# A change to a kernel

A Trainium2 kernel in Tile. Each change is traced through the code before it is run; then its result is given, and at the end why.

## The inputs

From the reference program:

~~~python
D_MODEL = 1024
BATCH = 1
SEQ = 512
DEPTH = 2
CHUNK = 64
N_A_LAYERS = DEPTH // 2
N_B_LAYERS = DEPTH - N_A_LAYERS
MIX_WIDTH = D_MODEL
MEM_TOKENS = 256
MEM_HEADS = 4
MEM_WIDTH = D_MODEL // 4
MEM_HEAD_DIM = MEM_WIDTH // MEM_HEADS
A_WIDTH = MIX_WIDTH - MEM_WIDTH
A_HEADS = 4
A_HEAD_DIM = A_WIDTH // A_HEADS
A_CONV = 4
B_HEAD_DIM = 64
B_HEADS = A_WIDTH // B_HEAD_DIM
B_WIDTH = B_HEADS * B_HEAD_DIM
BAND_CHUNKS = 9
BAND = BAND_CHUNKS * CHUNK
KV_PAD = BAND - CHUNK
MAX_REL = 128
REL_SIZE = MAX_REL + CHUNK
D_FF = ((8 * D_MODEL // 3 + 127) // 128) * 128
FFN_CONV = 3
A_IN = 4 * A_WIDTH + 2 * A_HEADS + MEM_WIDTH
B_IN = B_WIDTH + MEM_WIDTH
EPS = 1e-6
kernel_name = "yoco_mlstm_chunkband_memxattn_convffn"
_drawn_inputs = setup_inputs
def setup_inputs(seed: int = 0) -> dict:
    key = jax.random.key(seed)
    ks = jax.random.split(key, 24)
    f32 = jnp.float32
    def nrm(k, shape, scale):
        return jax.random.normal(k, shape, f32) * scale
    gate_b = jnp.concatenate([
        nrm(ks[5], (N_A_LAYERS, A_HEADS), 0.1),
        jnp.linspace(3.0, 6.0, A_HEADS, dtype=f32)[None, :] + nrm(ks[6], (N_A_LAYERS, A_HEADS), 0.1),
    ], axis=-1)
    return {
        "x": nrm(ks[0], (BATCH, SEQ, D_MODEL), 1.0),
        "mem": nrm(ks[1], (BATCH, MEM_TOKENS, D_MODEL), 1.0),
        "norm_mix_g": 1.0 + nrm(ks[2], (DEPTH, D_MODEL), 0.1),
        "norm_ffn_g": 1.0 + nrm(ks[3], (DEPTH, D_MODEL), 0.1),
        "a_w_in": nrm(ks[4], (N_A_LAYERS, D_MODEL, A_IN), D_MODEL ** -0.5),
        "a_gate_b": gate_b,
        "a_conv_w": nrm(ks[7], (N_A_LAYERS, A_CONV, 2 * A_WIDTH), A_CONV ** -0.5),
        "a_conv_b": nrm(ks[8], (N_A_LAYERS, 2 * A_WIDTH), 0.02),
        "a_head_g": 1.0 + nrm(ks[9], (N_A_LAYERS, A_WIDTH), 0.1),
        "a_w_out": nrm(ks[10], (N_A_LAYERS, MIX_WIDTH, D_MODEL), MIX_WIDTH ** -0.5),
        "kv_norm_g": 1.0 + nrm(ks[11], (D_MODEL,), 0.1),
        "w_kv": nrm(ks[12], (D_MODEL, 2 * B_WIDTH), D_MODEL ** -0.5),
        "b_w_in": nrm(ks[13], (N_B_LAYERS, D_MODEL, B_IN), D_MODEL ** -0.5),
        "b_rel_bias": nrm(ks[14], (N_B_LAYERS, B_HEADS, REL_SIZE), 0.5),
        "b_w_out": nrm(ks[15], (N_B_LAYERS, MIX_WIDTH, D_MODEL), MIX_WIDTH ** -0.5),
        "mem_w_kv": nrm(ks[16], (DEPTH, D_MODEL, 2 * MEM_WIDTH), D_MODEL ** -0.5),
        "ffn_w_up": nrm(ks[17], (DEPTH, D_MODEL, 2 * D_FF), D_MODEL ** -0.5),
        "ffn_conv_w": nrm(ks[18], (DEPTH, FFN_CONV, D_FF), FFN_CONV ** -0.5),
        "ffn_conv_b": nrm(ks[19], (DEPTH, D_FF), 0.02),
        "ffn_w_down": nrm(ks[20], (DEPTH, D_FF, D_MODEL), D_FF ** -0.5),
        "final_g": 1.0 + nrm(ks[21], (D_MODEL,), 0.1),
    }
def setup_inputs(seed=0):
    import zlib
    import numpy as np
    out = dict(_drawn_inputs(seed))
    spreads = {}
    factors = {'a_conv_b': 7.497, 'kv_norm_g': 2.909, 'ffn_conv_b': 4.31}
    for name, (base, spread) in spreads.items():
        noise = np.random.default_rng([zlib.crc32(name.encode()), seed]).standard_normal(out[name].shape)
        drawn = base * np.exp(spread * noise) if base else spread * noise
        out[name] = __import__('jax').numpy.asarray(drawn.astype(out[name].dtype))
    for name, factor in factors.items():
        out[name] = (out[name] * factor).astype(out[name].dtype)
    return out
~~~

## The kernel

This version passes the check below. Parts that the changes do not touch are left out, as marked.

~~~python
from contextlib import ExitStack
from itertools import islice
import concourse.bass as bass
import concourse.tile as tile
from concourse import mybir
from concourse._compat import with_exitstack
from concourse.masks import make_identity
F32 = mybir.dt.float32
F32R = mybir.dt.float32r
I32 = mybir.dt.int32
AF = mybir.ActivationFunctionType
ALU = mybir.AluOpType
AX = mybir.AxisListType
P = 128
D = 1024
S = 512
KT = D // P
TT = S // P
MEM = 256
AW = 768
AH = 4
DH = AW // AH
BH = 12
HD = 64
DFF = 2816
RW = 640
FT = DFF // P
EPS = 1e-6
NEG = -1e30
BIG = 3e38
VECS = (
    (("gmix", 16), ("gffn", 16), ("gkv", 8), ("cw", 48), ("cb", 12), ("hg", 6)),
    (("fw0", 66), ("fb0", 22)),
    (("fw1", 66), ("fb1", 22)),
)
PLAIN, LAST, LATE = 2, 6, 8
LOADS = [(0, 2, 0, 4), (0, 2, 4, 6), (0, 2, 6, 8)]
LOADS += [(2, 4, 2 * i, 2 * i + 2) for i in range(4)]
LOADS += [(4 * g, 4 * g + 4, 2 * i, 2 * i + 2) for g in (1, 2, 3) for i in range(4)]
EARLY, BEHIND_NORM = ({4: 1, 5: 1}, {7: 1}), (1, 1)
LATE_ROW = {11: 2, 12: 3, 13: 4, 14: 5, 15: 0, 16: 1, 17: 6, 18: 7}
UNITS = {PLAIN + i: tuple((i, j) for j in range(*LOADS[i][2:])) for i in range(len(LOADS))}
H = S // 2
def f(ap):
    return ap.bitcast(F32)
@with_exitstack
def trunk(
    ctx: ExitStack,
    tc: tile.TileContext,
    x,
    mem,
    vecs,
# ... lines 53 to 64 left out
):
    nc = tc.nc
    V, A, G = nc.vector, nc.scalar, nc.gpsimd
    cpool = ctx.enter_context(tc.tile_pool(name="cpool", bufs=1))
    pool = ctx.enter_context(tc.tile_pool(name="pool", bufs=1))
    psum = ctx.enter_context(tc.tile_pool(name="psum", bufs=1, space=bass.MemoryType.PSUM))
    HALF = 16
# ... lines 72 to 74 left out
    bufs = {tag: n for tag, (n, _) in sizes.items()}
    pbufs = {"mm": 3, "sc": 3, "tr": 2}
    count = [0]
    dram = ctx.enter_context(tc.tile_pool(name="dram", bufs=1, space=bass.MemoryType.DRAM))
    def sb(tag, shape, dtype=F32):
        count[0] += 1
        return pool.tile(shape, dtype, tag=tag, name=f"{tag}{count[0]}", bufs=bufs[tag])
    def ps(tag):
        count[0] += 1
        return psum.tile([P, S], F32, tag=tag, name=f"p{tag}{count[0]}", bufs=pbufs[tag])
    for tag, (n, size) in sizes.items():
        pool.tile([P, size], F32, tag=tag, name=f"first_{tag}", bufs=n)
    smalls = [0]
    def small(n=4, dtype=F32):
        smalls[0] += 1
        i = smalls[0] % 26
        return sb("s0" if i < 6 else "s1" if i < 12 else "s2", [P, 16], dtype)[:, :n]
    ident = cpool.tile([P, P], F32, name="ident")
    make_identity(nc, ident)
    ones = cpool.tile([P, P], F32, name="ones")
    V.memset(ones, 1.0)
    onesr = cpool.tile([P, P], F32R, name="onesr")
    V.tensor_copy(onesr, ones)
    maskf = cpool.tile([P, P], F32, name="maskf")
# ... lines 99 to 103 left out
    eps = cpool.tile([P, 1], F32, name="eps")
    V.memset(eps, EPS)
    mcf = cpool.tile([P, 3, 2], F32, name="mcf")
# ... lines 107 to 112 left out
    HEADS = (slice(0, HD), slice(HD, P))
    pin = tc.keep_in_program_order
    def split(hi, lo, src, on_act=True, pinned=False):
        high = A.copy(hi, src) if on_act else V.tensor_copy(hi, src)
        low = V.tensor_tensor(out=lo, in0=src, in1=f(hi), op=ALU.subtract)
        if pinned:
            pin(high)
            pin(low)
    def load(src, a, b, extra=None):
        n = b + (extra.shape[-1] if extra is not None else 0)
        raw = sb("wr", [P, D])[:, : a * n].rearrange("p (a b) -> p a b", a=a)
        if isinstance(src, list):
            for i, one in enumerate(src):
                nc.sync.dma_start(raw[:, i, :], one)
        else:
            nc.sync.dma_start(raw[:, :, :b], src)
        if extra is not None:
            nc.sync.dma_start(raw[:, :, b:], extra)
        return raw
    turn = [0]
    def weight_tiles(a, b, block=None):
        i = turn[0] % 3 if block is None else block
        turn[0] = i + 1
        tiles = []
        for tag in ("wh", "wl"):
            t = sb(f"{tag}{i}", [P, D + HALF * (i < 2)], F32R)
            at = HALF if i < 2 and (block is None) == (tag == "wh") else 0
            tiles.append(t[:, at : at + a * b].rearrange("p (a b) -> p a b", a=a))
        return tiles
    def parts(raw, pinned=False, block=None):
        _, a, b = raw.shape
        hi, lo = weight_tiles(a, b, block)
        split(hi, lo, raw, pinned=pinned)
        return hi, lo
    def halves(raw):
        _, a, b = raw.shape
        return weight_tiles(a, b)
    def weights(*args):
        return parts(load(*args))
    def rows(w, c0, n, k0=0, k1=None):
        k1 = k1 if k1 is not None else w.shape[0] // P
        return w[k0 * P : k1 * P, c0 : c0 + n].rearrange("(k p) c -> p k c", p=P)
    def mm3(o, lh, ll, rh, rl, first, last, more=False):
        nc.tensor.matmul(o, lh, rh, start=first, stop=False, skip_group_check=more)
        nc.tensor.matmul(o, lh, rl, start=False, stop=False, skip_group_check=more)
        nc.tensor.matmul(o, ll, rh, start=False, stop=last, skip_group_check=more)
    def project(w, c0, act, tag="mm"):
        n = len(act)
        wh, wl = weights(rows(w, c0, P), n, P)
        o = ps(tag)
        for k in range(n):
            mm3(o, wh[:, k, :], wl[:, k, :], act[k][0], act[k][1], k == 0, k == n - 1)
            yield
        return o
    def run(gen):
        while True:
            try:
                next(gen)
            except StopIteration as end:
                return end.value
    def chain(*gens):
        for g in gens:
            yield from g
    def pair_of(a, b):
        first = yield from a
        second = yield from b
        return first, second
    def weave(job, filler, each, lead=0):
        due = lead
        for n in chain([0], job):
            due += each if n is None else each * n
            while due >= 1:
                due -= 1
                next(filler, None)
    def until(there, filler):
        while not there():
            next(filler)
    def rsqrt(y, v):
        n = v.shape[-1]
        yi = y.bitcast(I32)
        V.tensor_scalar(yi, v.bitcast(I32), 1, None, op0=ALU.logical_shift_right)
        V.tensor_scalar(yi, yi, -1, 0x5F3759DF, op0=ALU.mult, op1=ALU.add)
        t = small(n)
        for _ in range(3):
            V.tensor_mul(t, y, y)
            V.scalar_tensor_tensor(t, t, -0.5, v, op0=ALU.mult, op1=ALU.mult)
            V.scalar_tensor_tensor(y, t, 1.5, y, op0=ALU.add, op1=ALU.mult)
    def diagonal(c):
        cs = [small(TT, F32R) for _ in range(2)]
        split(*cs, c, on_act=False)
        dgs = []
        for c in cs:
# ... lines 205 to 213 left out
    def spread(dgs, tag):
        o = ps(tag)
        for i, dg in enumerate(dgs):
            nc.tensor.matmul(o, onesr, dg, start=i == 0, stop=i == 1)
        return o
    def logarithms():
        pin(A.preload_act_table_set("natural_log_exp_and_others"))
    class Norm:
        def __init__(self):
            self.acc = self.row = None
        def add(self, t):
            if self.acc is None:
                self.acc = sb("rb", [P, S])
                A.activation(self.acc, t, AF.Square)
            else:
                sq = sb("t", [P, S])
                A.activation(sq, t, AF.Square)
                V.tensor_add(self.acc, self.acc, sq)
        def finish(self):
            parts = [sb("t", [P, S], F32R) for _ in range(2)]
            split(*parts, self.acc)
            yield 7.4
            o = ps("sc")
            for i, part in enumerate(parts):
                nc.tensor.matmul(o, onesr, part, start=i == 0, stop=i == 1)
            v, r, t = sb("rb", [P, S]), sb("t", [P, S]), sb("t", [P, S])
            A.activation(t, o, AF.Ln, scale=1.0 / D, bias=eps)
            V.tensor_scalar(v, o, 1.0 / D, EPS, op0=ALU.mult, op1=ALU.add)
            A.activation(r, t, AF.Exp, scale=-0.5)
            A.activation(t, r, AF.Square)
            yield 4
            V.scalar_tensor_tensor(t, t, -0.5, v, op0=ALU.mult, op1=ALU.mult)
            self.row = sb("rb", [P, S])
            V.scalar_tensor_tensor(self.row, t, 1.5, r, op0=ALU.add, op1=ALU.mult)
        def scale(self, o):
            v, r, t, self.col = small(), small(), small(), small()
            V.tensor_scalar(v, o, 1.0 / D, EPS, op0=ALU.mult, op1=ALU.add)
            A.activation(t, o, AF.Ln, scale=1.0 / D, bias=eps)
            A.activation(r, t, AF.Exp, scale=-0.5)
            V.tensor_mul(t, r, r)
            V.scalar_tensor_tensor(t, t, -0.5, v, op0=ALU.mult, op1=ALU.mult)
            V.scalar_tensor_tensor(self.col, t, 1.5, r, op0=ALU.add, op1=ALU.mult)
        def diagonals(self):
            self.dg = diagonal(self.col)
        def spread(self):
            b = spread(self.dg, "sc")
            self.row = sb("rb", [P, S])
            V.tensor_copy(self.row, b)
    def scaled(t, g):
        hi, lo = sb("u", [P, S], F32R), sb("u", [P, S], F32R)
        A.activation(hi, t, AF.Copy, scale=g)
        V.scalar_tensor_tensor(lo, t, g, f(hi), op0=ALU.mult, op1=ALU.subtract)
        return hi, lo
    col = {}
    raw_vectors = {}
    def load_vectors(i, stage=None, copy=V.tensor_copy):
        n = sum(k for _, k in VECS[i])
        at = sum(k for group in VECS[:i] for _, k in group)
# ... lines 272 to 274 left out
        if stage != 0:
            tp = ps("tr")
            nc.tensor.transpose(tp[:, :n], raw_vectors[i][:n, :], ident[:n, :n])
            cols = cpool.tile([P, n], F32, name=f"cols{i}")
# ... lines 279 to 283 left out
    gateb = cpool.tile([P, 2 * AH], F32, name="gateb")
    spill = [dram.tile([P, D], F32, name=f"memkv{l}") for l in range(2)]
# ... lines 286 to 293 left out
    xr = [xw[T // 2][:, (T % 2) * D : (T % 2 + 1) * D] for T in range(TT)]
    kraw1 = [load(rows(mem_w_kv[1], 0, MEM, 4 * u, 4 * u + 4), 4, MEM) for u in range(2)]
    load_vectors(0, 0)
    for T in range(TT):
        nc.sync.dma_start(xr[T], x[T * P : (T + 1) * P, :])
    nc.sync.dma_start(gateb, bass.AP(tensor=a_gate_b.tensor, offset=a_gate_b.offset, ap=[[0, P], [1, 2 * AH]]))
    vraw1 = [load(rows(mem_w_kv[1], MEM, MEM, 4 * u, 4 * u + 4), 4, MEM) for u in range(2)]
    def key_products(os_, wh, wl, k0):
        for k in range(wh.shape[1]):
            for i, o in enumerate(os_):
                c = slice(i * P, (i + 1) * P)
                mm3(o, wh[:, k, c], wl[:, k, c], *memT[k0 + k], k0 + k == 0, k0 + k == KT - 1)
    def value_products(os_, wh, wl, k0):
        for k in range(wh.shape[1]):
            for m, o in enumerate(os_):
                lh, ll = (t[:, m * P : (m + 1) * P] for t in memT[k0 + k])
                mm3(o, lh, ll, wh[:, k, :], wl[:, k, :], k0 + k == 0, k0 + k == KT - 1)
    def value_products_by_parts(os_, wh, wl, k0):
        n = wh.shape[1]
        for part, w in ((0, wh), (1, wh), (0, wl)):
            for k in range(n):
                for m, o in enumerate(os_):
                    a = memT[k0 + k][part][:, m * P : (m + 1) * P]
                    first = k0 + k == 0 and part == 0 and w is wh
                    nc.tensor.matmul(o, a, w[:, k, :], start=first, stop=w is wl and k0 + k == KT - 1)
    kept = []
    def store():
        for o, t in kept:
            pin(G.dma_start(o, t))
        kept.clear()
    def keep(l, i, os_, copy=V.tensor_copy):
        t = sb("u", [P, S])
        for c, o in enumerate(os_):
            copy(t[:, c * MEM : (c + 1) * MEM], o)
        kept.append((spill[l][:, i * S : (i + 1) * S], t))
    def two_banks(*tags):
        return [ps(tag)[:, :MEM] for tag in tags]
    memT, xT = [], []
    norm = Norm()
    ss = small(2 * TT).rearrange("p (c t) -> p c t", c=2)
    def square(T, c, on_act):
        sq, xc, sm = sb("t", [P, S]), xr[T][:, c * S : (c + 1) * S], ss[:, c, T : T + 1]
        if on_act:
            A.activation(sq, xc, AF.Square, accum_out=sm)
        else:
            V.tensor_tensor_reduce(
                out=sq, in0=xc, in1=xc, scale=1.0, scalar=0.0, op0=ALU.mult, op1=ALU.add, accum_out=sm
            )
    def x_tile(j):
        tp = ps(("sc", "tr")[j % 2])
        for T in range(TT):
            nc.tensor.transpose(tp[:, T * P : (T + 1) * P], xr[T][:, j * P : (j + 1) * P], ident)
        xT.append(sb("fh" if j < KT // 2 else "fl", [P, S]))
        A.copy(xT[j], tp)
    acts, scaled_x = [], []
    xspill = dram.tile([KT, P, S], F32, name="xspill")
    def x_scaled(j):
        scaled_x.append(sb("t", [P, S]))
        pin(
            V.scalar_tensor_tensor(
                scaled_x[j], xT[j], col["gmix"][:, j : j + 1], norm.row, op0=ALU.mult, op1=ALU.mult
            )
        )
        acts.append((sb("u", [P, S], F32R), sb("u", [P, S], F32R)))
        A.copy(acts[j][0], scaled_x[j])
    def x_low(j):
        V.tensor_tensor(out=acts[j][1], in0=scaled_x[j], in1=f(acts[j][0]), op=ALU.subtract)
    def reload_x():
        for j in range(KT):
            xT[j] = sb("fh" if j < KT // 2 else "fl", [P, S])
            tc.keep_in_program_order(nc.sync.dma_start(xT[j], xspill[j]))
    def value_weights(hf, u):
        n = AW // 2
        ex = rows(a_w_in, 4 * AW, 2 * AH, 2 * u, 2 * u + 2) if hf else None
        return load(rows(a_w_in, 2 * AW + hf * n, n, 2 * u, 2 * u + 2), 2, n, ex)
    with tc.manual_schedule(engines={mybir.EngineType.PE, mybir.EngineType.Activation, mybir.EngineType.DVE}):
        logarithms()
        w = ps("mm")
        def warm(n):
            for _ in range(n):
                nc.tensor.matmul(w[:, :P], ones, ones, start=True, stop=True)
        def memory_rows(q, tag, ks):
            tp = ps(tag)
            for i in ks:
                for m in range(2):
                    nc.tensor.transpose(
                        tp[:, (2 * i + m) * P : (2 * i + m + 1) * P], memr[q][:, m, i * P : (i + 1) * P], ident
                    )
            return tp
        def high_low():
            return [sb("u", [P, S], F32R) for _ in range(2)]
        def step(products, os_, k, order):
            for a, b in order:
                for i, o in enumerate(os_):
                    c = slice(i * P, (i + 1) * P)
                    st, mv = kv[k][a], memT[k][b]
                    first, last = (k, (a, b)) == (0, order[0]), (k, (a, b)) == (KT - 1, order[-1])
                    if products == "keys":
                        nc.tensor.matmul(o, st[:, c], mv, start=first, stop=last)
                    else:
                        nc.tensor.matmul(o, mv[:, c], st[:, MEM:], start=first, stop=last)
# ... lines 395 to 401 left out
        def low(pair, src, c):
            V.tensor_tensor(out=pair[1][:, c], in0=src[:, c], in1=f(pair[0])[:, c], op=ALU.subtract)
        first, second = slice(0, MEM), slice(MEM, S)
# ... lines 405 to 462 left out
        V.tensor_tensor(out=vws1[1][1], in0=vraw1[1], in1=f(vws1[1][0]), op=ALU.subtract)
        x_scaled(1)
        V.tensor_tensor(out=vw[0][1], in0=raw, in1=f(vw[0][0]), op=ALU.subtract)
# ... lines 466 to 471 left out
    def head_queries(t, scale=1.0):
        qs, ls = ([sb("u", [P, S], F32R) for _ in range(2)] for _ in range(2))
        for h, r in enumerate(HEADS):
            G.memset(f(ls[h])[HEADS[1 - h], :], 0.0)
            A.activation(qs[h][r, :], t[r, :], AF.Copy, scale=scale)
            V.scalar_tensor_tensor(ls[h][r, :], t[r, :], scale, f(qs[h])[r, :], op0=ALU.mult, op1=ALU.subtract)
        for h, r in enumerate(HEADS):
            A.copy(qs[h][HEADS[1 - h], :], f(qs[h])[r, :])
        return qs, ls
    def head_keys(t):
        ks = [sb("u", [P, S], F32R) for _ in range(2)]
        for h, r in enumerate(HEADS):
            A.copy(ks[h][r, :], t[r, :])
            V.tensor_tensor(out=ks[h][HEADS[1 - h], :], in0=t[r, :], in1=f(ks[h])[r, :], op=ALU.subtract)
        return ks
    def head_scores(o, h, q, tsl, k, c, first, keys_first=False):
        for i, part in enumerate(q):
            a, b = part[h][:, tsl], k[h][:, c]
            if keys_first:
                a, b = b, a
            nc.tensor.matmul(o, a, b, start=first and i == 0, stop=i == 1)
    def load_memory_kv(l):
        raw = sb("wr", [P, D])
        nc.sync.dma_start(raw, spill[l])
        k = head_keys(raw[:, :S])
        vs = []
        for m in range(2):
            v = sb("u", [P, S], F32R).rearrange("p (h c) -> p h c", h=4)
            src = raw[:, S + m * MEM : S + (m + 1) * MEM].rearrange("p (h c) -> p h c", h=4)
            split(v[:, :, :HD], v[:, :, HD:], src)
            vs.append(v)
        return k, vs
    def values(outs):
        s, t = sb("t", [P, S]), sb("t", [P, S])
        for o, r in zip(outs, HEADS):
            A.copy(t[r, :], o[HD:, :])
            V.tensor_tensor(out=s[r, :], in0=o[:HD, :], in1=t[r, :], op=ALU.add)
        hi, lo = sb("u", [P, S], F32R), sb("u", [P, S], F32R)
        split(hi, lo, s)
        return hi, lo
    def queries(o, row):
        if row is None:
            return head_queries(o, HD**-0.5)
        q = sb("t", [P, S])
        V.scalar_tensor_tensor(q, o, HD**-0.5, row, op0=ALU.mult, op1=ALU.mult)
        return head_queries(q)
    def scores(outs, q, tsl, k, c):
        for h in range(2):
            head_scores(outs[h], h, q, tsl, k, c, True)
    def memory_attention(q, kv, hp, mixes):
# ... lines 522 to 526 left out
        def softmax(T2):
            ss = [ps("sc").rearrange("p (t m) -> p t m", t=2) for _ in range(2)]
            for i in range(2):
                T = 2 * T2 + i
                scores([s[:, i, :] for s in ss], q, slice(T * P, (T + 1) * P), k, slice(hp * MEM, (hp + 1) * MEM))
                yield
            for h in range(2):
                mx, sm = small(2), small(2)
                V.tensor_reduce(mx, ss[h], axis=AX.X, op=ALU.max, negate=True)
                e = sb("t", [P, S]).rearrange("p (t m) -> p t m", t=2)
                for i in range(2):
# ... lines 538 to 543 left out
        def transposed(T2):
            for h in range(2):
                tp = ps("tr").rearrange("p (a t c) -> p a t c", a=2, t=2)
                for i in range(2):
                    for a in range(2):
                        nc.tensor.transpose(tp[:, a, i, :], es[T2, h][:, i, a * P : (a + 1) * P], ident)
                tsl = slice(2 * T2 * P, 2 * (T2 + 1) * P)
                split(pth[h][:, :, tsl], ptl[h][:, :, tsl], tp.rearrange("p a t c -> p a (t c)"))
                yield
# ... lines 553 to 558 left out
            o2 = ps("tr")
# ... lines 560 to 565 left out
    class OutProjection:
        def __init__(self, w, mixes, *groups):
            self.w, self.mixes, self.o = w, mixes, {}
            self.groups, self.n = groups, [0] * len(groups)
        def part(self, g, *ks):
            j0, j1, tag = self.groups[g]
            if j0 not in self.o:
                self.o.update((j, ps(tag)) for j in range(j0, j1))
            cols = slice(j0 * P, j1 * P)
            wh, wl = weights([self.w[k * P : (k + 1) * P, cols] for k in ks], len(ks), (j1 - j0) * P)
            for i, k in enumerate(ks):
                self.n[g] += 1
                for j in range(j0, j1):
                    c = slice((j - j0) * P, (j - j0 + 1) * P)
                    mm3(self.o[j], wh[:, i, c], wl[:, i, c], *self.mixes[k], self.n[g] == 1, self.n[g] == KT)
                    yield
        def finish(self, mixer):
            logarithms()
            norm = mixer.norm
            for j in range(KT):
                o = self.o[j] if j in self.o else run(project(self.w, j * P, self.mixes))
                V.tensor_add(xT[j], xT[j], o)
                pin(G.dma_start(xspill[j], xT[j]))
                norm.add(xT[j])
                mixer.act.append(scaled(xT[j], mixer.gain[:, j : j + 1]))
                for _ in range(EARLY[mixer.l].get(j, 0)):
                    next(mixer.forms)
    class ChannelMixer:
        def __init__(self, l, gain, beside):
            self.l, self.act, self.norm, self.gain, self.beside = l, [], Norm(), gain, beside
            self.forms = self.block_sums()
            self.w, self.fw, self.fb = ffn_w_up[l], col[f"fw{l}"], col[f"fb{l}"]
            self.hid, self.down, self.loaded = [], {}, set()
            self.y = dram.tile([KT, P, S], F32, name=f"without_row{l}")
        def taps(self, j, acc, src):
            for c in (1, 0):
                n = 2 - c
                V.scalar_tensor_tensor(
                    acc[:, n:], src[:, : S - n], self.fw[:, c * FT + j : c * FT + j + 1], acc[:, n:],
                    op0=ALU.mult, op1=ALU.add,
                )
                yield
        def last_tap(self, j, acc, src):
            A.activation(
                acc, src, AF.Identity, scale=self.fw[:, 2 * FT + j : 2 * FT + j + 1], bias=self.fb[:, j : j + 1]
            )
        def keep(self, t):
            hi, lo = sb("u", [P, S], F32R), sb("u", [P, S], F32R)
            split(hi, lo, t)
            self.hid.append((hi, lo))
        def plain(self, j):
            gate = project(self.w, DFF + j * P, self.act)
            up = project(self.w, j * P, self.act, "sc")
            if self.norm.row is None:
                both = pair_of(gate, up)
                weave(self.norm.finish(), both, 1)
                for _ in range(BEHIND_NORM[self.l]):
                    next(self.forms)
                og, ou = yield from both
            else:
                og = yield from gate
                ou = None
            acc, src = sb("t", [P, S]), sb("t", [P, S])
            V.tensor_tensor(out=src, in0=og, in1=self.norm.row, op=ALU.mult)
            self.last_tap(j, acc, src)
            for _ in self.taps(j, acc, src):
                pass
            A.activation(acc, acc, AF.Silu)
            if ou is None:
                ou = yield from up
            V.tensor_tensor(out=acc, in0=ou, in1=acc, op=ALU.mult)
            self.keep(acc)
        def block_sums(self):
            self.sums = []
            for k in range(KT // 2):
                b1, b2 = sb("u", [P, S]), sb("u", [P, S])
                for t, i in ((b1, k), (b2, k + KT // 2)):
                    A.activation(t, xT[i], AF.Copy, scale=self.gain[:, i : i + 1])
                forms = []
                ta, tb = sb("t", [P, S]), sb("t", [P, S])
                for o, x, y in (
                    (ta[:, :H], b1[:, H:], b1[:, :H]),
                    (ta[:, H:], b2[:, H:], ta[:, :H]),
                    (tb[:, :H], b2[:, H:], b1[:, H:]),
                    (tb[:, H:], b2[:, :H], ta[:, H:]),
                ):
                    V.tensor_tensor(out=o, in0=x, in1=y, op=ALU.subtract)
                for t in (ta, tb):
                    hi, lo = sb("u", [P, S], F32R), sb("u", [P, S], F32R)
                    split(hi, lo, t)
                    forms += [(hi[:, :H], lo[:, :H]), (hi[:, H:], lo[:, H:])]
                self.sums.append(forms)
                yield
        def load_down(self, q):
            k0, k1, j0, j1 = LOADS[q]
            return load(rows(ffn_w_down[self.l], j0 * P, (j1 - j0) * P, k0, k1), k1 - k0, (j1 - j0) * P)
        def down_products(self, q, j):
            k0, k1, j0, _ = LOADS[q]
            w = self.down[q]
            o = ps("tr")
            c = slice((j - j0) * P, (j - j0 + 1) * P)
            for k in range(k0, k1):
                mm3(o, w[0][:, k - k0, c], w[1][:, k - k0, c], *self.hid[k], k == k0, k == k1 - 1)
            return q, j, o
        def add(self, q, j, o):
            k0, k1, _, _ = LOADS[q]
            t = sb(("bias", "t")[self.l], [P, S])
            A.copy(t, o)
            if k0:
                G.dma_start((self.y if k1 <= LATE else xspill)[j], t, accum_op=ALU.add)
            else:
                G.dma_start(self.y[j], t)
        def load_late(self, j):
            t = sb("bias", [P, S])
            nc.sync.dma_start(t, self.y[j])
            return t
        def late_row(self, j, t):
            V.tensor_mul(t, t, self.norm.row)
            G.dma_start(xspill[j], t, accum_op=ALU.add)
        def buffers(self):
            self.raw = sb("pt", [P, 5 * S])
            self.s = sb("pt", [P, 5 * S])
        def load_pair(self, j):
            k = (j % 2) * D
            gate = self.raw[:, k : k + D].rearrange("p (a b) -> p a b", a=KT)
            nc.sync.dma_start(gate, rows(self.w, DFF + j * P, P))
            return load(rows(self.w, j * P, P), KT, P), gate
        def products(self, o, w, act, first=False):
            n = KT // 2
            for k in range(n):
                mm3(o[:, :H], w[0][:, k], w[1][:, k], *act[k], first and k == 0, k == n - 1, True)
        def b(self, i, t):
            n = KT // 2
            return [tuple(x[:, t * H : (t + 1) * H] for x in p) for p in self.act[i * n : (i + 1) * n]]
        def t(self, i):
            return [p[i - 1] for p in self.sums]
        def later(self):
            prep, tail = Forms(self, PLAIN), None
            prep.split_up()
            prep.sums()
            prep.split_second()
            prep.sum_third()
            prep.split_sums()
            prep.sum_fourth()
            prep.split_down()
            prep.split_gate()
            with tc.manual_schedule(
                engines={mybir.EngineType.PE, mybir.EngineType.Activation, mybir.EngineType.DVE}
            ):
                for j in range(PLAIN, FT):
                    self.beside()
                    tail, prep = self.step(j, prep, Forms(self, j + 1) if j + 1 < FT else None, tail)
            for part in (
                tail.last_block, tail.scaled, tail.first_tap, tail.scaled_up,
                tail.second_tap, tail.third_tap, tail.silu, tail.gated, tail.split,
            ):
                part()
        def step(self, j, w, nxt, tail):
            def then(o, *names):
                for name in names if o is not None else ():
                    getattr(o, name)()
            def sum_products(o, r, w, i):
                self.products(r, w, self.t(i))
                A.copy(o, r[:, :H])
            new = Tail(self, j)
            late = self.load_late(LATE_ROW[j]) if j in LATE_ROW else None
            then(tail, "last_block", "scaled")
            w.split_fourth()
            then(tail, "scaled_up")
            r1, r2, new.r3 = ps("mm"), ps("mm"), ps("sc")
            new.up, new.u3, new.pre = sb("t", [P, S]), sb("t", [P, S]), sb("t", [P, S])
            self.products(r1, w.a11, self.b(0, 0), True)
            A.copy(new.up[:, :H], r1[:, :H])
            then(tail, "first_tap", "second_tap", "third_tap")
            self.products(r2, w.a12, self.b(1, 0), True)
            if j == PLAIN:
                w.down_products(0, 2)
            V.tensor_tensor(out=new.up[:, :H], in0=new.up[:, :H], in1=r2[:, :H], op=ALU.add)
            sum_products(new.up[:, H:], r1, w.s2, 2)
            then(tail, "silu")
            then(nxt, "sums")
            self.products(new.r3, w.s1, self.t(1), True)
            then(tail, "gated")
            then(nxt, "split_second", "sum_third")
            sum_products(new.u3[:, :H], r1, w.s3, 3)
            then(tail, "split")
            then(nxt, "split_up")
            V.tensor_tensor(out=new.pre[:, H:], in0=new.u3[:, :H], in1=new.r3[:, :H], op=ALU.add)
            if j > PLAIN:
                w.down_products(0, 2)
            then(nxt, "split_sums", "sum_fourth")
            w.add_down(0)
            then(nxt, "split_gate")
            w.add_down(1)
            then(nxt, "split_down")
            sum_products(new.pre[:, :H], r1, w.a22, 4)
            w.down_products(2, 4)
            self.products(new.r3, w.s4, self.b(1, 1))
            w.add_down(2)
            w.add_down(3)
            if late is not None:
                self.late_row(LATE_ROW[j], late)
            return new, nxt
    class Forms:
        def __init__(self, mixer, j):
            self.mixer = mixer
            self.units = UNITS.get(j, ())
            self.up, self.gate = mixer.load_pair(j)
            self.o = []
            self.raw_down = {q: mixer.load_down(q) for q, _ in dict(self.units).items() if q not in mixer.loaded}
            mixer.loaded.update(self.raw_down)
            self.s13 = mixer.s[:, :D].rearrange("p (a b) -> p a b", a=KT)
            self.s24 = mixer.s[:, D : 2 * D].rearrange("p (a b) -> p a b", a=KT)
        def halves(self, t):
            n = KT // 2
            return t[:, :n], t[:, n:]
        def form(self, src):
            hi, lo = (sb(tag, [P, S], F32R).rearrange("p (a b) -> p a b", a=KT // 2) for tag in ("fh", "fl"))
            split(hi, lo, src)
            return hi, lo
        def sub(self, o, x, y, op=ALU.subtract):
            V.tensor_tensor(out=o, in0=x, in1=y, op=op)
        def sums(self):
            a21, a22 = self.halves(self.gate)
            s1, s2 = self.halves(self.s13)[0], self.halves(self.s24)[0]
            self.sub(s1, a21, a22, ALU.add)
            self.sub(s2, s1, self.halves(self.up)[0])
        def split_second(self):
            self.s2 = self.form(self.halves(self.s24)[0])
        def sum_third(self):
            self.sub(self.halves(self.s13)[1], self.halves(self.up)[0], self.halves(self.gate)[0])
        def split_up(self):
            self.a11, self.a12 = zip(*(self.halves(t) for t in parts(self.up, block=0)))
        def split_sums(self):
            self.s1, self.s3 = zip(*(self.halves(t) for t in parts(self.s13, block=1)))
        def sum_fourth(self):
            s2, s4 = self.halves(self.s24)
            self.sub(s4, self.halves(self.up)[1], s2)
        def split_down(self):
            for q, raw in self.raw_down.items():
                self.mixer.down[q] = parts(raw)
        def split_gate(self):
            self.a22 = self.form(self.halves(self.gate)[1])
        def split_fourth(self):
            self.s4 = self.form(self.halves(self.s24)[1])
        def down_products(self, a, b):
            self.o += [self.mixer.down_products(*u) for u in self.units[a:b]]
        def add_down(self, i):
            if i < len(self.units):
                self.mixer.add(*self.o[i])
    class Tail:
        def __init__(self, mixer, j):
            self.mixer, self.j = mixer, j
        def last_block(self):
            c = self.up[:, H:]
            V.tensor_tensor(out=c, in0=c, in1=self.r3[:, :H], op=ALU.add)
        def scaled(self):
            V.tensor_mul(self.pre, self.pre, self.mixer.norm.row)
        def scaled_up(self):
            if self.j >= LATE:
                V.tensor_mul(self.up, self.up, self.mixer.norm.row)
        def first_tap(self):
            self.acc = sb("t", [P, S])
            self.mixer.last_tap(self.j, self.acc, self.pre)
            self.taps = self.mixer.taps(self.j, self.acc, self.pre)
        def second_tap(self):
            next(self.taps)
        def third_tap(self):
            next(self.taps)
        def silu(self):
            A.activation(self.acc, self.acc, AF.Silu)
        def gated(self):
            V.tensor_tensor(out=self.acc, in0=self.up, in1=self.acc, op=ALU.mult)
        def split(self):
            self.mixer.keep(self.acc)
    def channel_mixer(mixer):
        weave(mixer.plain(0), mixer.forms, 0.0625)
        mixer.buffers()
        skips = -(turn[0] + 2 * (PLAIN - 1)) % 3
        for j in range(1, PLAIN):
            turn[0] += j <= skips
            weave(mixer.plain(j), mixer.forms, 0.0625)
        run(mixer.forms)
        mixer.later()
        reload_x()
        return mixer.hid[FT - LAST :]
    def pair(t):
        return bass.AP(tensor=t.tensor, offset=t.offset, ap=[list(t.ap[0]), [DH + P, 2], [1, DH]])
    act = acts
    w_in = a_w_in
    ic = cpool.tile([P, TT, AH], F32, name="ic")
    lf = cpool.tile([P, TT, AH], F32, name="lf")
    gt = cpool.tile([P, TT, 2 * AH], F32, name="gt")
    vh = [[None] * TT for _ in range(2)]
    vl = [[None] * TT for _ in range(2)]
    def value_columns(hf):
        n = AW // 2
        os_ = [ps(t) for t in ("mm", "mm", "mm", "sc")]
        for u in range(4):
            if hf:
                wh, wl = vw.pop()
                for j in range(2 * u + 2, min(2 * u + 4, KT)):
                    if j < KT - 1:
                        x_scaled(j + 1)
                    x_low(j)
                    if j == 2 * u + 2:
                        vw.append(parts(value_weights(1, u + 1), pinned=True))
            else:
                wh, wl = parts(value_weights(0, u))
            nn = wh.shape[-1]
            for i in range(2):
                k = 2 * u + i
                for T in range(TT):
                    lh, ll = (t[:, T * P : (T + 1) * P] for t in act[k])
                    mm3(os_[T][:, :nn], lh, ll, wh[:, i, :], wl[:, i, :], k == 0, k == KT - 1)
                    yield
        for T in range(TT):
# ... lines 883 to 890 left out
    e, u, c, r = (cpool.tile([P, TT, AH], F32, name=f"gate{i}") for i in range(4))
    tot = cpool.tile([AH, 16], F32, name="tot")
    acol = cpool.tile([P, TT, AH], F32, name="acol")
    floor2 = cpool.tile([P, TT, AH], F32, name="floor2")
    NEXT = 4
    RO = [0, 512, 896, 1152, 1280]
    exponents = dram.tile([TT, AH, S], F32, name="exponents")
    order = [(h, s) for h in range(AH) for s in range(TT)]
    spreads = {}
    def spread_exponents(i):
        if i < len(order):
            h, s = order[i]
            row = exponents[s, h : h + 1, s * P :]
            spreads[h, s] = sb("bias", [P, S])[:, : S - s * P]
            src = bass.AP(tensor=row.tensor, offset=row.offset, ap=[[0, P], [1, S - s * P]])
            pin(G.dma_start(spreads[h, s], src))
    def gate_rows():
        V.tensor_copy(ic, gt[:, :, :AH])
        V.scalar_tensor_tensor(e, fg, -1.0, fg, op0=ALU.mult, op1=ALU.min)
        A.activation(e, e, AF.Exp)
        V.tensor_scalar(u, e, 1.0, None, op0=ALU.add)
# ... lines 912 to 914 left out
        yield
        pin(V.tensor_mul(c, c, r))
        V.tensor_tensor(out=lf, in0=lf, in1=c, op=ALU.subtract)
        V.scalar_tensor_tensor(lf, fg, 0.0, lf, op0=ALU.min, op1=ALU.subtract)
        yield
        yield
        lfp, icp = ps("tr"), ps("tr")
# ... lines 922 to 933 left out
        pin(V.tensor_tensor(out=ar, in0=icp[:AH, :], in1=br, op=ALU.subtract))
# ... lines 935 to 965 left out
        pin(V.tensor_tensor(out=mr, in0=mr, in1=br, op=ALU.add))
        V.tensor_scalar(mr, mr, -40.0, None, op0=ALU.max)
        yield
        tp = ps("tr")
# ... lines 970 to 977 left out
        acc = sb("t", [P, S])
        cw, cb = col["cw"], col["cb"]
        A.activation(acc, o, AF.Identity, scale=cw[:, 36 + c : 37 + c], bias=cb[:, c : c + 1])
# ... lines 981 to 989 left out
    hg = cpool.tile([P, 6], F32, name="hg")
    V.tensor_scalar(hg, col["hg"], 0.5, None, op0=ALU.mult)
    def o_tile(j):
        o = yield from project(w_in, 3 * AW + j * P, act)
        t = sb("u", [P, S])
        A.activation(t, o, AF.Tanh, scale=0.5)
        V.tensor_scalar(t, t, hg[:, j : j + 1], hg[:, j : j + 1], op0=ALU.mult, op1=ALU.add)
        return t
    qs, ks, og = [None] * 6, [None] * 6, [None] * 6
    def a_tiles(*js):
        for j in js:
            qs[j] = yield from qk_tile(j)
            ks[j] = yield from qk_tile(6 + j)
        for j in js:
            og[j] = yield from o_tile(j)
    memq = [None] * 2
    def a_memory_queries(hp):
        memq[hp] = queries((yield from project(w_in, 4 * AW + 2 * AH + hp * P, act)), None)
# ... lines 1008 to 1024 left out
            o = ps("sc")
# ... lines 1026 to 1032 left out
        def products(s):
            if not nums:
                nums.extend(ps("tr") for _ in range(2))
            for o, c in zip(nums, (3 * P, 2 * P) if odd else (0, P)):
                mm3(
                    o[:, s * P :], vh[hp][s][:, c : c + P], vl[hp][s][:, c : c + P],
                    pt[:, RO[s] : RO[s + 1]], pt[:, 1280 + RO[s] : 1280 + RO[s + 1]], s == 0, s == TT - 1,
                )
            yield
# ... lines 1042 to 1056 left out
        st = ps("sc")
# ... lines 1058 to 1064 left out
        V.tensor_tensor(out=z, in0=st[:, :, 1], in1=floor2[:, :, h], op=ALU.max)
# ... lines 1066 to 1104 left out
    def bias_rows():
        i = len(reps)
        rep = dram.tile([P, RW], F32, name=f"rep{i}")
        src = bass.AP(tensor=b_rel_row.tensor, offset=b_rel_row.offset + i * RW, ap=[[0, P], [1, RW]])
        tc.keep_in_program_order(G.dma_start(rep, src))
        corner = bass.AP(tensor=rep.tensor, offset=rep.offset + P - 1 + S - HD, ap=[[RW - 1, HD], [1, HD]])
        tc.keep_in_program_order(G.dma_start(corner, maskf[HD:, :HD]))
        reps.append(rep)
    def more_rows():
        if len(reps) < BH:
            bias_rows()
    mixer = ChannelMixer(0, col["gffn"][:, 0:8], more_rows)
# ... lines 1117 to 1121 left out
        wh, wl = weights(rows(ffn_w_down[0], j * P, P, FT - LAST, FT), LAST, P)
        o = ps("mm")
# ... lines 1124 to 1130 left out
    norm = norm2
    mixes = [None] * KT
    memq = [None] * 2
    def hi_at(pt, s, T, n=1):
        return pt[:, s * 640 + (T + 1) * P : s * 640 + (T + 1 + n) * P]
    def lo_at(pt, s, T, n=1):
        return pt[:, (3 - s) * 640 + (T - s) * P : (3 - s) * 640 + (T - s + n) * P]
    def blocks(pt, o, step, n):
        a = pt[:, o : o + P]
        return bass.AP(tensor=a.tensor, offset=a.offset, ap=[list(a.ap[0]), [step, n], [1, P]])
    def project_pair(j):
        def times_row(o):
            t = sb("t", [P, S])
            V.tensor_tensor(out=t, in0=o, in1=norm.row, op=ALU.mult)
            return t
# ... lines 1146 to 1151 left out
        tp = ps("mm")
# ... lines 1153 to 1172 left out
            ss = [ps("sc")[:, :n] for _ in range(2)]
# ... lines 1174 to 1186 left out
        def transposed(T):
            n = (T + 1) * P
            for h in range(2):
                tp = ps("tr")
                for b in range(T + 1):
                    nc.tensor.transpose(tp[:, b * P : (b + 1) * P], es[T, h][:, b * P : (b + 1) * P], ident)
                split(
                    blocks(pts[h], (T + 1) * P, 640, T + 1), blocks(pts[h], 3 * 640 + T * P, -768, T + 1),
                    tp[:, :n].rearrange("p (b t) -> p b t", t=P),
                )
            yield
# ... lines 1198 to 1207 left out
            o2 = ps("tr")
# ... lines 1209 to 1215 left out
    def b_memory_queries(hp):
        memq[hp] = queries((yield from project(b_w_in, AW + hp * P, act)), norm.row)
# ... lines 1218 to 1239 left out
    mixer = ChannelMixer(1, col["gffn"][:, 8:16], lambda: None)
# ... lines 1241 to 1243 left out
        G.dma_start(fgb[hf], bass.AP(tensor=final_g.tensor, offset=final_g.offset + hf * S, ap=[[0, P], [1, S]]))
    xt = [[None] * 2 for _ in range(TT)]
    def token_major(T, hf):
        tp = ps("tr")
        for i in range(4):
            nc.tensor.transpose(tp[:, i * P : (i + 1) * P], xT[4 * hf + i][:, T * P : (T + 1) * P], ident)
        xt[T][hf] = sb("u", [P, S])
        A.copy(xt[T][hf], tp)
    sums = [[] for _ in range(TT)]
    def add_squares(T, t):
        if len(sums[T]) == 1:
            V.tensor_scalar(sums[T][0], sums[T][0], 4.0 / D, 4 * EPS, op0=ALU.mult, op1=ALU.add)
        elif sums[T]:
            last = sums[T].pop()
            V.scalar_tensor_tensor(sums[T][0], last, 4.0 / D, sums[T][0], op0=ALU.mult, op1=ALU.add)
        sums[T].append(small(1))
        sq = sb("t", [P, S])
        A.activation(sq[:, : t.shape[-1]], t, AF.Square, accum_out=sums[T][-1])
    def final_norm(T):
        v, r, t = small(1), small(1), small(1)
        first, second = sums[T]
# ... lines 1265 to 1267 left out
        V.scalar_tensor_tensor(t, r, v, r, op0=ALU.mult, op1=ALU.mult)
        V.scalar_tensor_tensor(r, t, 3.0, r, op0=ALU.add, op1=ALU.mult)
# ... lines 1270 to 1281 left out
        os_ = [ps(t) for t in (("mm", "mm", "mm", "sc") if hf == 0 else ("sc", "sc", "tr", "tr"))]
# ... lines 1283 to 1289 left out
                    os_[Ts[0]] = ps("mm")
# ... lines 1291 to 1313 left out
    row = np.flip(a["b_rel_bias"][0], 1)
# ... lines 1315 to 1334 left out
def kernel(**inputs):
# ... lines 1336 to 1340 left out
    for name, a in _layout(inputs).items():
        a = _np.ascontiguousarray(a)
        arrays[f"in_{name}_dram"] = a
        args.append(nc.dram_tensor(f"in_{name}_dram", a.shape, mybir.dt.from_np(a.dtype), kind="ExternalInput").ap())
    args.append(nc.dram_tensor("out_0_dram", (S, D), F32, kind="ExternalOutput").ap())
# ... lines 1346 to 1350 left out
~~~

## The check

Each version is built for the chip and then run in the instruction-level simulator with its race detector on. The run must end, and the outputs must be finite and agree with the reference within bounds. A version can fail by a data race, a semaphore race, a deadlock, NaN or inf, wrong values, a read of memory that it has not written, or a refusal by the build. The simulator fills memory that was never written with NaN and refuses most reads of bytes that still belong to an earlier tile. Tile gives a tile its slot at its first write; tiles of one tag take their slots in the order in which the code first writes them, while other ready work may be reordered; a deadlock over slots is found when the kernel is built. The race detector takes semaphore waits and drains, with what follows from them, as order. Queue order serves between TensorE's matmuls and transposes, except in the row-tile case below; on another engine it does not order a compute instruction's write after an earlier compute instruction's read, whatever the distance. It also counts as data races, when nothing orders them, two engines on one PSUM bank and 32-partition quadrant, reads included; two matmuls from different row tiles of one tiling mode into one bank and quadrant; and two Pool instructions in which different Q7 cores both read or both write the same 16 partitions, the cores being counted from each operand's start partition. A wait on an engine's compute instruction covers its earlier compute instructions. Most reads of SBUF or PSUM bytes last written under another tensor's name are refused, padding included.

## Change 1, to the kernel above

~~~diff
--- before.py
+++ after.py
@@ -37,10 +37,10 @@
 LOADS = [(0, 2, 0, 4), (0, 2, 4, 6), (0, 2, 6, 8)]
 LOADS += [(2, 4, 2 * i, 2 * i + 2) for i in range(4)]
 LOADS += [(4 * g, 4 * g + 4, 2 * i, 2 * i + 2) for g in (1, 2, 3) for i in range(4)]
-EARLY, BEHIND_NORM = ({4: 1, 5: 1}, {7: 1}), (1, 1)
+EARLY, BEHIND_NORM = ({4: 1, 5: 1}, {5: 1, 7: 1}), (2, 2)
 LATE_ROW = {11: 2, 12: 3, 13: 4, 14: 5, 15: 0, 16: 1, 17: 6, 18: 7}
 UNITS = {PLAIN + i: tuple((i, j) for j in range(*LOADS[i][2:])) for i in range(len(LOADS))}
-H = S // 2
+H, SENT = S // 2, 5
 def f(ap):
     return ap.bitcast(F32)
 @with_exitstack
@@ -156,9 +156,9 @@
         nc.tensor.matmul(o, lh, rh, start=first, stop=False, skip_group_check=more)
         nc.tensor.matmul(o, lh, rl, start=False, stop=False, skip_group_check=more)
         nc.tensor.matmul(o, ll, rh, start=False, stop=last, skip_group_check=more)
-    def project(w, c0, act, tag="mm"):
+    def project(w, c0, act, tag="mm", parts=None):
         n = len(act)
-        wh, wl = weights(rows(w, c0, P), n, P)
+        wh, wl = parts or weights(rows(w, c0, P), n, P)
         o = ps(tag)
         for k in range(n):
             mm3(o, wh[:, k, :], wl[:, k, :], act[k][0], act[k][1], k == 0, k == n - 1)
@@ -221,14 +221,21 @@
     class Norm:
         def __init__(self):
             self.acc = self.row = None
-        def add(self, t):
-            if self.acc is None:
+        def add(self, t, sent=False, new=False):
+            if self.acc is None or new:
+                if new:
+                    self.first = self.acc
                 self.acc = sb("rb", [P, S])
                 A.activation(self.acc, t, AF.Square)
             else:
                 sq = sb("t", [P, S])
                 A.activation(sq, t, AF.Square)
-                V.tensor_add(self.acc, self.acc, sq)
+                if sent:
+                    pin(G.dma_start(self.acc, sq, accum_op=ALU.add))
+                else:
+                    V.tensor_add(self.acc, self.acc, sq)
+        def join(self):
+            V.tensor_add(self.acc, self.acc, self.first)
         def finish(self):
             parts = [sb("t", [P, S], F32R) for _ in range(2)]
             split(*parts, self.acc)
@@ -586,8 +593,10 @@
                 o = self.o[j] if j in self.o else run(project(self.w, j * P, self.mixes))
                 V.tensor_add(xT[j], xT[j], o)
                 pin(G.dma_start(xspill[j], xT[j]))
-                norm.add(xT[j])
+                norm.add(xT[j], sent=j < SENT, new=j == SENT)
                 mixer.act.append(scaled(xT[j], mixer.gain[:, j : j + 1]))
+                if j == KT - 1:
+                    norm.join()
                 for _ in range(EARLY[mixer.l].get(j, 0)):
                     next(mixer.forms)
     class ChannelMixer:
@@ -613,26 +622,19 @@
             hi, lo = sb("u", [P, S], F32R), sb("u", [P, S], F32R)
             split(hi, lo, t)
             self.hid.append((hi, lo))
-        def plain(self, j):
-            gate = project(self.w, DFF + j * P, self.act)
-            up = project(self.w, j * P, self.act, "sc")
-            if self.norm.row is None:
-                both = pair_of(gate, up)
-                weave(self.norm.finish(), both, 1)
-                for _ in range(BEHIND_NORM[self.l]):
-                    next(self.forms)
-                og, ou = yield from both
-            else:
-                og = yield from gate
-                ou = None
+        def weights_of(self, j, up):
+            return weights(rows(self.w, j * P + (0 if up else DFF), P), KT, P)
+        def plain_chain(self, j, up, w=None):
+            return project(self.w, j * P + (0 if up else DFF), self.act, "sc" if up else "mm", w)
+        def plain_gate(self, j, og):
             acc, src = sb("t", [P, S]), sb("t", [P, S])
             V.tensor_tensor(out=src, in0=og, in1=self.norm.row, op=ALU.mult)
             self.last_tap(j, acc, src)
             for _ in self.taps(j, acc, src):
                 pass
             A.activation(acc, acc, AF.Silu)
-            if ou is None:
-                ou = yield from up
+            return acc
+        def plain_end(self, acc, ou):
             V.tensor_tensor(out=acc, in0=ou, in1=acc, op=ALU.mult)
             self.keep(acc)
         def block_sums(self):
@@ -699,16 +701,33 @@
             return [tuple(x[:, t * H : (t + 1) * H] for x in p) for p in self.act[i * n : (i + 1) * n]]
         def t(self, i):
             return [p[i - 1] for p in self.sums]
-        def later(self):
-            prep, tail = Forms(self, PLAIN), None
+        def first_plain(self):
+            both = pair_of(self.plain_chain(0, False), self.plain_chain(0, True))
+            weave(self.norm.finish(), both, 1)
+            self.turn = -(turn[0] + 2) % 3
+            turn[0] += self.turn
+            self.next_gate = self.weights_of(1, False)
+            for _ in range(BEHIND_NORM[self.l]):
+                next(self.forms)
+            og, ou = run(both)
+            self.plain_end(self.plain_gate(0, og), ou)
+        def second_plain(self):
+            og = run(self.plain_chain(1, False, self.next_gate))
+            ou = run(self.plain_chain(1, True))
+            prep = Forms(self, PLAIN)
             prep.split_up()
             prep.sums()
             prep.split_second()
+            acc = self.plain_gate(1, og)
             prep.sum_third()
             prep.split_sums()
+            self.plain_end(acc, ou)
             prep.sum_fourth()
+            prep.split_gate()
             prep.split_down()
-            prep.split_gate()
+            return prep
+        def later(self, prep):
+            tail = None
             with tc.manual_schedule(
                 engines={mybir.EngineType.PE, mybir.EngineType.Activation, mybir.EngineType.DVE}
             ):
@@ -738,8 +757,6 @@
             A.copy(new.up[:, :H], r1[:, :H])
             then(tail, "first_tap", "second_tap", "third_tap")
             self.products(r2, w.a12, self.b(1, 0), True)
-            if j == PLAIN:
-                w.down_products(0, 2)
             V.tensor_tensor(out=new.up[:, :H], in0=new.up[:, :H], in1=r2[:, :H], op=ALU.add)
             sum_products(new.up[:, H:], r1, w.s2, 2)
             then(tail, "silu")
@@ -754,13 +771,22 @@
             if j > PLAIN:
                 w.down_products(0, 2)
             then(nxt, "split_sums", "sum_fourth")
-            w.add_down(0)
+            if j > PLAIN:
+                w.add_down(0)
             then(nxt, "split_gate")
-            w.add_down(1)
-            then(nxt, "split_down")
+            if j > PLAIN:
+                w.add_down(1)
+                then(nxt, "split_down")
             sum_products(new.pre[:, :H], r1, w.a22, 4)
-            w.down_products(2, 4)
+            if j > PLAIN:
+                w.down_products(2, 4)
             self.products(new.r3, w.s4, self.b(1, 1))
+            if j == PLAIN:
+                w.down_products(0, 2)
+                w.add_down(0)
+                w.add_down(1)
+                w.down_products(2, 4)
+                then(nxt, "split_down")
             w.add_down(2)
             w.add_down(3)
             if late is not None:
@@ -839,14 +865,11 @@
         def split(self):
             self.mixer.keep(self.acc)
     def channel_mixer(mixer):
-        weave(mixer.plain(0), mixer.forms, 0.0625)
+        mixer.first_plain()
         mixer.buffers()
-        skips = -(turn[0] + 2 * (PLAIN - 1)) % 3
-        for j in range(1, PLAIN):
-            turn[0] += j <= skips
-            weave(mixer.plain(j), mixer.forms, 0.0625)
+        prep = mixer.second_plain()
         run(mixer.forms)
-        mixer.later()
+        mixer.later(prep)
         reload_x()
         return mixer.hid[FT - LAST :]
     def pair(t):
~~~

### Trace

1. Hunks in order.
- Constants: `EARLY` for layer 1 gains `5: 1`; `BEHIND_NORM` becomes (2, 2); `SENT = 5`.
- `project` accepts ready `parts`.
- `Norm.add`: Pool DMA accumulate of `sq` (tag t) into `self.acc` (tag rb); second accumulator; `join`.
- `finish` of `OutProjection`: passes `sent`, `new`; joins at j = 7.
- `plain` cut into `weights_of`, `plain_chain`, `plain_gate`, `plain_end` (wr, wh/wl, mm, sc, t, u).
- `first_plain`, `second_plain`: `turn` moved, tile 1 gate weights loaded early, `Forms(PLAIN)` work interleaved.
- `step`: for j == PLAIN the down products (tr) and `split_down` move to the end.
- `channel_mixer` calls the new methods.

2. Count of `next(forms)`. `block_sums` yields 4 times. Layer 0: EARLY 2 plus BEHIND_NORM 2 gives 4. Layer 1: the same. No bare `next` meets StopIteration, and `self.sums` is full before `later`.

3. Are `xT` reads early enough to see the un-added value? Block k reads `xT[k]` and `xT[k+4]`. Layer 0: k=0 at j=4, k=1 at j=5. Layer 1: k=0 at j=5 (needs 0, 4), k=1 at j=7 (needs 1, 5). Each follows its `V.tensor_add(xT[j], xT[j], o)`. Closed.

4. Norm sum. j=0: `acc is None`, A = x0². j=1..4: `sent`, DMA adds into A. j=5: `new`, `first = A`, B = x5². j=6, 7: vector adds to B. `join` gives B + A: all eight terms. Both DMA operands are F32 in SBUF, the queue is GpSimd, which the Trainium skill ("DMA: Bandwidth & Descriptors") names as the queue for accumulation. That page warns that an accumulate beside another access loses data; here `self.acc` is a pool tile named as `out` of every DMA, so each depends on the former writer and `join` on the last. Other callers of `add` keep defaults.

5. rb slots. At `join` A and B are live; the mixer norm in the old `finish` already held `v` and then `row`. A and B together are two, and A is released at `join`. The `sizes` table is left out, so whether an earlier `norm.row` takes a needed slot cannot be counted. In layer 1 its printed readers (`project_pair`, `b_memory_queries`) precede the mixes they feed.

6. Weight rotation. `weave` on `finish`: the leading 0 gives nothing, 7.4 gives 7 steps, 0.4 + 4 gives 4 more. Eleven steps: 8 of gate 0, 3 of up 0. Let gate 0 take block a; up 0 takes a+1; T = `turn[0]` ≡ a+2. The skip is `-(T+2) % 3`, so afterwards `turn[0]` ≡ -2 ≡ 1. `next_gate` always takes block 1, up 1 takes block 2, and `turn[0]` = 3. Then `split_up` (block=0) sets 1, `split_sums` (block=1) sets 2, `split_down` takes block 2.

7. Does `next_gate` collide with up 0, which has five k-trips unwritten? Up 0 is in block 1 when a = 0, i.e. T ≡ 2, skip 2. Then wh1/wl1 are requested while up 0's tile still has readers later in the code. With a second slot it fits at once; with one slot the split waits for up 0's remaining matmuls, which need only `act`, their weights and a held sc bank. This lies outside `manual_schedule`, and slots come at first write, so the matmuls can be scheduled ahead. The split holds no resource those matmuls need. For a = 1 the block is gate 0's, fully read; for a = 2 it is idle. The value of a depends on lines left out.

8. Behind that wait, is there a cycle through tags t or u? Order of first writes: finish's `parts`, `t`, `r`, then `ta`, `tb` of two blocks, then `src`, `acc`. `ta`/`tb` are released by splits into u. Neither depends on wh1. Tag wr: gate 1 raw, up 1 raw, `Forms.up`, one `raw_down`. All but `Forms.up` are released by splits that wait only on matmuls written earlier or on up 0's rest; `Forms.up` is released by its last reader, `sum_fourth`. No cycle shows.

9. u pressure. All four blocks of sums (16 tiles) now exist before `hid[0]`, `hid[1]`. Before the change they existed by `run(mixer.forms)`, together with 16 `act` tiles and 4 hid tiles. At the last block now: 16 act + 12 sums + b1, b2 + 4 new = 34, below the 36 held at entry to `later`. In layer 1's `finish`, one more block (4 tiles, plus b1/b2 briefly) lives beside the mixes (16) and the growing act: at j=7, 16 + 16 + 8 + 2 = 42, against 38 before, less mixes released once the last projection's matmuls end, which precede `add(xT[7])`. After that release the peak is under 36. Between j=5 and j=7: 16 mixes + 14 act + 4 sums = 34 after j=6; layer 0 holds 38 at that point in both versions. Closed by the layer 0 count.

10. fh/fl against `xT`. `xT` occupies four slots each of fh and fl; `form` needs them. `split_second` and `split_gate` come after the last block sum in code, and `xT`'s readers (spill DMA, Square, `scaled`, block sums) need no fh slot. Free of a cycle.

11. PSUM in `second_plain`. `og` of tile 1 in mm, `ou` in sc; mm holds og0, og1 (2 of 3); sc holds finish's `o`, ou0, ou1 (3 of 3 at most, the first released by `Ln` and `tensor_scalar`). Each chain starts with `k == 0` on its own bank.

12. `prep` order. `sums` writes s1, s2; `split_second` reads s2; `sum_third` writes the second half of `s13` before `split_sums`; `sum_fourth` writes s4 from s2. `mixer.buffers()` runs before `Forms` reads `mixer.s`. `nxt.sums` in step 2 follows `w.split_fourth()` as before.

13. Step j = 2. `UNITS[2]` = (0,0)..(0,3), all on `down[0]` in block 2, reading `hid[0]`, `hid[1]`, both kept before `later`. New order: `down_products(0, 2)` takes both tr banks, `add_down(0)`, `add_down(1)` copy them out, `down_products(2, 4)` reuses them, `split_down` of step 3, then `add_down(2)`, `add_down(3)`. Under manual order, which block does that `split_down` take? `nxt.split_sums` left `turn[0]` = 2, so block 2, now after every reader of `down[0]`. The old code did it before `down_products(2, 4)`, so the new order is looser. On ACT the split's copy sits before `add_down(2)`, and waits only on matmuls whose banks were freed by copies earlier in the queue. No cycle.

14. r3 accumulation: `s1` with `first=True`, `s4` adding later; tr products use other banks. `self.o` indices 0..3 match `units`. For j ≥ 3 the sequence is unchanged; `k0 == 0` stores to `self.y[0..3]` precede the accumulates of steps 5 and 6.

15. Weighing. No fault is certain. The open risks are a slot deadlock on wh1/wl1 or rb, whose counts are left out, and the SBUF accumulate DMA. The riskiest new access is `G.dma_start(self.acc, sq, accum_op=ALU.add)`, closed by `V.tensor_add(self.acc, self.acc, self.first)` reading the tracked tile. The version is expected to pass.

Verdict before the run: it passes the check (chance of passing: 73 in 100).

### Result

The version passed the check. It also gave the right result on a Trainium2 chip.

## Why change 1 passed

A near version deadlocked:

~~~text
DeadlockException: Deadlock detected!
Tile wh2670_3328 (needed by I-3330, InstTensorCopy from kernel.py::116) is waiting for a slot of tag 'wh2' of pool 'pool' (bufs=1); all of that tag's slots are held by wh2650_3219.
Tile wr707_3565 (needed by I-3566, InstDMACopy from kernel.py::128) is waiting for a slot of tag 'wr' of pool 'pool' (bufs=3); all of that tag's slots are held by wr653_3231, wr680_3401, wr681_3403.
Tile ptr676_3377 (needed by I-3378, InstMatmult from kernel.py::156) is waiting for a slot of tag 'tr' of pool 'psum' (bufs=2); all of that tag's slots are held by ptr672_3357, ptr673_3364.
[cut]
~~~

From that version to this one:

~~~diff
--- before.py
+++ after.py
@@ -777,5 +777,5 @@
             if j > PLAIN:
                 w.add_down(1)
-            then(nxt, "split_down")
+                then(nxt, "split_down")
             sum_products(new.pre[:, :H], r1, w.a22, 4)
             if j > PLAIN:
@@ -787,4 +787,5 @@
                 w.add_down(1)
                 w.down_products(2, 4)
+                then(nxt, "split_down")
             w.add_down(2)
             w.add_down(3)
~~~

The tightest place is `then(nxt, "split_down")` in `step` at `j == PLAIN`. `split_sums` leaves `turn[0]` at 2, so `split_down` always writes block 2, and the message gives tag `wh2` one slot. That slot holds `down[0]`, which four units read at j = 2, while tag `tr` has two banks. The third unit gets a bank only after `A.copy(t, o)` in `add_down(0)`.

The rule comes from the code and the message: under `tc.manual_schedule` ScalarE keeps the written order, so a write waiting for a slot blocks the copies behind it.

The near version issued the split before `add_down(0)` and `add_down(1)`. `wh2670_3328` waited for `wh2650_3219`, the high half of `down[0]`: counting the `sb` and `ps` calls after `prep.split_down()` (650, 651) gives 670 for the split in step 2, and 672, 673 and 676 for its first three `tr` tiles. Its last readers needed `ptr676_3377`, which waited for `ptr672_3357` and `ptr673_3364`, whose copies stood behind the blocked split. The `wr` line likely follows from that stall. The build found the cycle, so no program came out.

This version puts the split after `w.down_products(2, 4)`, with both copies ahead of it. The original kernel split before `w.down_products(2, 4)`, yet was safe because both copies already preceded the split. For `j > PLAIN` each step has at most two units (the last step has none), all issued before the split.

The trace in hindsight. Step 13 decided it: it put `split_down` in block 2, after all readers of `down[0]`, with the copies that free `tr` earlier on ScalarE. That is the order the near version lost. Step 15 ranked the accumulate DMA as the riskiest access and left the `wh2` and `tr` cycle off its list of risks, although step 13 had closed it. Steps 5 and 7 rested on left-out lines (`sizes`, the starting value of `turn[0]`), and step 4 on Tile tracking `self.acc` as the DMA's output. The build settles the doubts over `wh1`/`wl1` and `rb` slots; the right values, on the chip too, support the accumulate sum.

To carry over. When matmuls or their PSUM copies are moved later inside a manually ordered block, check every write there that needs a single-slot tag: where the copies that free the banks needed by the slot's remaining readers are on the same engine as that write, and that engine keeps the written order, they must stand ahead of it.
